# A change to a kernel

A Trainium2 kernel in raw Bass. Each change is traced through the code before it is run; then its result is given, and at the end why.

## The inputs

From the reference program:

~~~python
D_MODEL = 2048
BATCH = 1
SEQ = 512
DEPTH = 1
DEC_BATCH = 8
DEC_SEQ = 8
PAST_LEN = 2048
PAGE_SIZE = 128
ATT_WIDTH = D_MODEL // 2
SSM_WIDTH = D_MODEL - ATT_WIDTH
HEAD_DIM = 128
N_ATT_HEADS = ATT_WIDTH // HEAD_DIM
SSM_GROUP = 16
N_SSM_GROUPS = SSM_WIDTH // SSM_GROUP
SSM_STATE = 64
D_FF = 4 * D_MODEL
Q_BLOCK = 128
ALPHA = (2 * DEPTH) ** 0.25
BETA = (8 * DEPTH) ** -0.25
LN_EPS = 1e-5
N_MOD = 6
IN_COLS = 3 * ATT_WIDTH + N_ATT_HEADS + SSM_WIDTH
SCALE = HEAD_DIM ** -0.5
FORGET_BIAS_LO = 2.0
FORGET_BIAS_HI = 10.0
kernel_name = "fox_s5_parallel_heads_deepnorm_adaln_step"
~~~

The reference program's inputs, by name, type and shape:

~~~text
x_prompt: float32 [1, 512, 2048]
x_sample: float32 [8, 8, 2048]
c_prompt: float32 [1, 2048]
c_sample: float32 [8, 2048]
cache_k: float32 [1, 160, 128, 8, 128]
cache_v: float32 [1, 160, 128, 8, 128]
cache_logf: float32 [1, 160, 128, 8]
state_ssm_re: float32 [1, 8, 64, 64]
state_ssm_im: float32 [1, 8, 64, 64]
page_table: int32 [8, 16]
w_ada: float32 [1, 2048, 12288]
b_ada: float32 [1, 12288]
w_in: float32 [1, 2048, 4104]
b_f: float32 [1, 8]
w_o: float32 [1, 2048, 2048]
a_re: float32 [1, 64, 64]
a_im: float32 [1, 64, 64]
log_dt: float32 [1, 64]
b_re: float32 [1, 64, 64, 16]
b_im: float32 [1, 64, 64, 16]
c_re: float32 [1, 64, 16, 64]
c_im: float32 [1, 64, 16, 64]
d_skip: float32 [1, 64, 16]
w_glu: float32 [1, 64, 16, 32]
b_glu: float32 [1, 64, 32]
ln1_g: float32 [1, 2048]
ln1_b: float32 [1, 2048]
w_up: float32 [1, 2048, 8192]
w_down: float32 [1, 8192, 2048]
ln2_g: float32 [1, 2048]
ln2_b: float32 [1, 2048]
~~~

## The kernel

This version passes the check below. Parts that the changes do not touch are left out, as marked.

~~~python
import math
from contextlib import ExitStack
import concourse.bass as bass
from concourse import mybir
ALU = mybir.AluOpType
ACT = mybir.ActivationFunctionType
AX = mybir.AxisListType
F32 = mybir.dt.float32
F32R = mybir.dt.float32r
I32 = mybir.dt.int32
P = 128
D = 2048
KC = D // P
SEQ = 512
NB = 8
NQ = 8
NS = NB * NQ
NT = SEQ // P
TILES = NT + 1
H = 8
DH = 128
AW = H * DH
# ... lines 23 to 25 left out
G = 64
GC = 16
# ... lines 28 to 31 left out
GP = G // 2
# ... lines 33 to 36 left out
SCALE = DH ** -0.5
# ... lines 38 to 45 left out
NR = 3
NW = 3
GK = 2
CW = 512
# ... lines 50 to 61 left out
def program(nc, a, o):
    with ExitStack() as ctx:
        base = 16512
        end = 229368
        def at(name, shape, off, dt=F32):
            n = 4
            for s in shape[1:]:
                n *= s
            assert base + off + n <= end, (name, base + off + n, end)
            return nc.alloc_sbuf_tensor_at(name, shape, dt, offset=base + off)
# ... lines 72 to 92 left out
        def S(name):
            if name in REUSED:
                name = REUSED[name][0]
            if name not in sems:
                sems[name] = ctx.enter_context(nc.semaphore(name))
            return sems[name]
# ... lines 99 to 106 left out
        W0 = 20224
        ident = const("ident", [P, P])
# ... lines 109 to 113 left out
        ones = const("ones", [1, P])
# ... lines 115 to 120 left out
        logf = const("logf", [H, SEQ + NS])
# ... lines 122 to 129 left out
        SL = GK * CW * 4
# ... lines 131 to 134 left out
        X0 = W0 + (NR + 2 * NW + 3) * SL
# ... lines 136 to 139 left out
        ps = [ctx.enter_context(nc.psum_tensor(f"ps{i}", [P, 512], F32)) for i in range(8)]
# ... lines 141 to 160 left out
        qTs = at("qTs", [P, H, NS], R0 + 61440)
        kTs = at("kTs", [P, H, NS], R0 + 63488)
# ... lines 163 to 172 left out
        PJ = [("k", AW, 0), ("k", AW + CW, 1), ("q", 0, 0), ("q", CW, 1),
              ("v", 2 * AW, 0), ("v", 2 * AW + CW, 1), ("u", 3 * AW + H, 0), ("u", 3 * AW + H + CW, 1)]
        NGC = KC // GK
# ... lines 176 to 191 left out
        def split_act(e, g, gl, first, hid):
            e.wait_ge(*raw_count(g))
            if not first:
                e.wait_ge(S("w_used"), g - NW + 1)
            nc.scalar.activation(whi[gl % NW][:, :, :], rawt(g)[:, :, :], ACT.Copy).then_inc(S("w_hi"), 1)
        def split_dve(e, g, gl):
            e.wait_ge(S("w_hi"), g + 1)
            nc.vector.tensor_tensor(wlo[gl % NW][:, :, :], rawt(g)[:, :, :],
                                    whi[gl % NW][:, :, :].bitcast(F32), ALU.subtract).then_inc(S("w_lo"), 1)
# ... lines 201 to 204 left out
        def pe_chunk(e, c, g0, gl0, kinds, nk, hi, lo, sm, free, after=None, need=None, close=True, end=None,
                     tiles=range(TILES), where=bank):
            for gi in range(nk // GK if end is None else end):
                e.wait_ge(S("w_lo"), g0 + gi + 1)
                hw, lw = whi[(gl0 + gi) % NW], wlo[(gl0 + gi) % NW]
                for k2 in range(GK):
                    k = gi * GK + k2
                    for t in tiles:
# ... lines 213 to 231 left out
                        if t == tiles[-1] and k2 == GK - 1:
                            mm.then_inc(S("w_used"), 1)
# ... lines 234 to 237 left out
        def norm_dve(e, own, name, src, t, wait, rnd=0, dst=None, st=None):
# ... lines 239 to 252 left out
            dst = src[0:r, :] if dst is None else dst
# ... lines 254 to 286 left out
        def turn_keep(e, t):
            for i, (tt, q) in enumerate(GROUPS):
# ... lines 289 to 291 left out
                if t < NT:
                    dst, src = xv[:, 4 * q:4 * q + 4, t * P:t * P + P], ps[4 + i % 2][:, :].rearrange(
                        "p (k n) -> p k n", k=4)
                else:
                    dst, src = xsv[:, 8 * q:8 * q + 8, :], ps[4 + i % 2][:, :].rearrange("p (k n) -> p k n", k=8)
                nc.scalar.activation(dst, src, ACT.Copy).then_inc(S("a_val"), 1)
        def modulate(e, own, j):
# ... lines 299 to 312 left out
            for k in (4 * j + 1, 4 * j + 3):
                e.wait_ge(S("m_hi"), k + j + 1)
                nc.vector.tensor_tensor(xlo[:, k, :], xv[:, k, :], xhi[:, k, :].bitcast(F32),
                                        ALU.subtract).then_inc(S("m_low"), 1)
            e.wait_ge(S("m_hi"), 5 * j + 5)
            nc.vector.tensor_tensor(xsm[:, ks, NS:2 * NS], xsv[:, ks, :], xsm[:, ks, 0:NS].bitcast(F32),
                                    ALU.subtract).then_inc(S("m_low"), 1)
# ... lines 320 to 326 left out
        def modulate_low(e, k):
            e.wait_ge(S("m_hi"), k + k // 4 + 1)
            nc.gpsimd.tensor_tensor(xlo[:, k, :], xv[:, k, :], xhi[:, k, :].bitcast(F32),
                                    ALU.subtract).then_inc(S("m_lo"), 1)
# ... lines 331 to 367 left out
        def turn_pool(e, name, i):
            e.wait_ge(S(name + "_hi"), i + 1)
            nc.gpsimd.tensor_tensor(turn_dst(i, 1), turn_src(i), turn_dst(i, 0).bitcast(F32),
                                    ALU.subtract).then_inc(S(name + "_lo"), 1)
# ... lines 372 to 398 left out
        def gate_dma(e, ev):
# ... lines 400 to 404 left out
            cols = slice(q * CW, q * CW + CW)
            e.wait_ge(S("gate_row"), i + 1)
            e.dma_start(gate_d[i // 4, :, cols], gstage[:, i % 2, :]).then_inc(S(f"gate_out{i % 2}"), 16)
        def gate_prompt(half, cs):
            return gate_d[half, 0:1, cs].to_broadcast([P, cs.stop - cs.start])
        def gate_sample(half, cs):
            return gate_d[half, 1:1 + NB, cs].unsqueeze(1).to_broadcast([NB, NQ, cs.stop - cs.start])
        def ada_evac(e, own, ev):
            kind, m = ev
            i = gate_index(m)
            if kind == "turn":
# ... lines 416 to 420 left out
                nc.vector.tensor_tensor(m4, m4, badaT[:, x:x + 4].unsqueeze(2).to_broadcast([P, 4, 9]),
# ... lines 422 to 427 left out
        def ada_event_pe(e, ev):
            kind, m = ev
            i = gate_index(m)
            if kind == "turn":
# ... lines 432 to 436 left out
                for b in range(4):
                    mm = nc.tensor.transpose(ps[7][:, b * P:b * P + P], gpart[m % 2][:, b * P:b * P + P], ident[:, :])
# ... lines 439 to 441 left out
            for b in range(4):
                mm = nc.tensor.transpose(ps[7][0:1 + NB, b * P:b * P + P], modT[:, 4 * ORD[m] + b, :], ident[:, :])
# ... lines 444 to 461 left out
                ada_event_pe(e, ev)
        tok = at("tok", [64, 3, AW], X0)
        usb = at("usb", [P, 8, NQ, NB], X0 + 12288)
        lfo = at("lfo", [P, TILES, H], X0 + 14336)
# ... lines 466 to 472 stand in the diff
        psum_ = at("psum_", [P, 4 * H], X0 + 61568)
        prc = at("prc", [P, 4 * H], X0 + 61696)
        NGT = len(PJ) * NGC
        def p_sp(e):
            e.wait_ge(S("w_used"), NGT)
            e.wait_ge(S("fcum"), 1)
            for r in (0, 32):
                e.dma_start(nraw[r:r + H, :], nfc[:, 0:SEQ]).then_inc(S("bf_in"), 16)
            ada_ready(e)
            e.wait_ge(S("csum_out0"), 64)
            e.wait_ge(S("csum_out1"), 64)
            e.wait_ge(S("w_used"), NGT)
            for i, src in enumerate([qs_d, o["k_sample"][0].rearrange("b q h d -> (b q) (h d)"), us_d]):
                e.dma_start(tok[:, i, :], src).then_inc(S("tok_in"), 16)
            e.wait_ge(S("ust_out"), 128)
            for i, n in enumerate(["a_re", "a_im"]):
                e.dma_start(prmr[:, i, :], a[n][0].rearrange("(gp r) n -> gp (r n)", r=2)).then_inc(S("prm_in"), 16)
            e.dma_start(ldi[:, :], a["log_dt"]).then_inc(S("prm_in"), 16)
            e.dma_start(d32i[:, :], a["d_skip"][0].rearrange("(gp r) c -> gp (r c)", r=2)).then_inc(S("prm_in"), 16)
            for i in range(2):
                e.dma_start(bgi[:, i, :, :], a["b_glu"][0][:, i * GC:(i + 1) * GC].rearrange(
                    "(k r) e -> k r e", k=8)).then_inc(S("prm_in"), 16)
            for i, n in enumerate(["c_re", "c_im"]):
# ... lines 496 to 500 left out
            for i, n in enumerate(["b_re", "b_im"]):
                e.dma_start(bt[:, i, :, :], a[n][0].rearrange("(gp r) n c -> (r n) gp c", r=2)).then_inc(
                    S("bt_in"), 16)
            e.wait_ge(S("tok_ev"), 2)
            e.wait_ge(S("usb_out"), 128)
            e.wait_ge(S("lf_out"), 32)
            e.wait_ge(S("k_out0"), 32)
            e.wait_ge(S("k_out1"), 32)
            for s in range(T):
                e.dma_start(U[s * GC:s * GC + GC, :, :], u_d.rearrange("(g c) s j -> s c g j", c=GC)[s]).then_inc(
# ... lines 511 to 532 stand in the diff
            e.wait_ge(S("lfo"), 1)
            e.dma_start(o["logf_prompt"][0, 0].rearrange("(t p) h -> p t h", p=P), lfo[:, 0:NT, :]).then_inc(
                S("lf_out"), 16)
            e.dma_start(o["logf_sample"][0].rearrange("b q h -> (b q) h"), lfo[0:NS, NT, :]).then_inc(S("lf_out"), 16)
            for t in range(NT):
                e.wait_ge(S("kout"), 2 * t + 2)
                e.dma_start(o["k_prompt"][0, 0, t * P:t * P + P].rearrange("s h d -> s (h d)"),
                            kout[t][:, :]).then_inc(S(f"k_out{t % 2}"), 16)
# ... lines 541 to 546 left out
            sh = [P, GP, GC]
            kr, ki = (prm[:, i, :].unsqueeze(2).to_broadcast(sh) for i in (12, 13))
            for (dst, x1, x2, op) in ((0, 0, 1, ALU.subtract), (1, 1, 0, ALU.add)):
                own(nc.gpsimd.tensor_tensor(bb[:, dst], kr, bt[:, x1], ALU.mult))
                own(nc.gpsimd.tensor_tensor(bbt[:, :, :], ki, bt[:, x2], ALU.mult))
                ins = nc.gpsimd.tensor_tensor(bb[:, dst], bb[:, dst], bbt[:, :, :], op)
                if dst == 0:
# ... lines 554 to 557 left out
            e.wait_ge(S("cc"), 2)
            for i in range(2):
                done = ("Y_re", "Y_im")[i]
                for k in range(2):
                    gs = slice(GH * k, GH * k + GH)
                    sh = [P, GH, T, GC]
                    pr, pi = (P9[:, 1:, x, gs].rearrange("p t g -> p g t").unsqueeze(3).to_broadcast(sh)
                              for x in (0, 1))
                    cr, ci = (cc[:, x, gs, :].unsqueeze(2).to_broadcast(sh) for x in (0, 1))
                    y = Y[i][:, gs, 1:, :]
                    nc.gpsimd.tensor_tensor(y, (cr, ci)[i], pr, ALU.mult)
                    own(nc.gpsimd.tensor_tensor(ytmp[:, :, :, :], (ci, cr)[i], pi, ALU.mult))
# ... lines 570 to 600 stand in the diff
                for b in range(4):
# ... lines 602 to 612 stand in the diff
                    if h >= 1:
                        e.wait_ge(S("p_exp"), 4 * (h - 1) + i + 1)
                    nc.tensor.matmul(ps[i][:, 0:w], hsel[:, h, :], nhl[:, 0:w], start=True, stop=True)
                    nc.tensor.matmul(ps[i][:, 0:w], qT[:, h, i * P:i * P + P], kT[:, h, 0:w], start=False, stop=True,
                                     skip_group_check=True).then_inc(S("p_s"), 1)
            def turn(h):
                for i in range(NT):
                    n = 4 * h + i
                    e.wait_ge(S("p_n"), n + 1)
                    if n >= 2:
                        e.wait_ge(S("p_T"), n - 1)
                    for k in range(i + 1):
                        mm = nc.tensor.transpose(ps[4 + i % 2][:, k * P:k * P + P], pb[h % 2][:, i, k * P:k * P + P],
                                                 ident[:, :])
# ... lines 627 to 649 stand in the diff
                        mm.then_inc(S("c_T"), 1)
# ... lines 651 to 671 stand in the diff
                    e.wait_ge(S("p_s"), n + 1)
                    d = ps[i][:, i * P:i * P + P]
                    own(nc.vector.tensor_tensor(d, d, diag[:, :], ALU.add))
                    nc.vector.tensor_reduce(pmx[:, n:n + 1], ps[i][:, 0:(i + 1) * P], AX.X, ALU.max,
                                            negate=True).then_inc(S("p_mx"), 1)
            def inverses(h):
                for n in range(4 * h, 4 * h + NT):
                    e.wait_ge(S("p_exp"), n + 1)
# ... lines 680 to 688 stand in the diff
                    prm_angle(e, own)
                if h == 1:
                    prm_gain(e, own)
# ... lines 692 to 702 stand in the diff
                for i in tiles:
                    n = 4 * h + i
                    e.wait_ge(S("p_mx"), n + 1)
                    w = (i + 1) * P
                    nc.scalar.activation(pb[h % 2][:, i, 0:w], ps[i][:, 0:w], ACT.Exp, bias=pmx[:, n:n + 1],
# ... lines 708 to 719 left out
                                         ps[4 + i % 2][:, 0:(i + 1) * P].rearrange("p (k n) -> p k n", n=P),
                                         ACT.Copy).then_inc(S("p_T"), 1)
            exps(0, range(NT))
            shares(0)
# ... lines 724 to 736 stand in the diff
                        nc.scalar.activation(Y[i][:, :, 0, :], cT, ACT.Copy, scale=(1.0, -1.0)[i])
                        nc.scalar.activation(cc[:, i], cT, ACT.Copy, scale=(1.0, -1.0)[i]).then_inc(S("cc"), 1)
                if h == H - 1:
                    e.wait_ge(S("powers"), 1)
# ... lines 741 to 743 left out
                nc.scalar.activation(qT[:, h, :], ps[6 + h % 2][:, :], ACT.Copy).then_inc(S("p_o"), 1)
        kpad_d = scratch("kpad_d", (G, GC, 15 * GC))
        zs_d = scratch("zs_d", (AW, T, NJ))
        GH = GP // 2
        NX = GP // 2
        Y = [at(f"Y{i}", [P, GP, T + 1, GC], W0 + 18432 * i) for i in range(2)]
        Sj = at("Sj", [P, NJ, 2, GP], W0 + 36864)
        ytmp = at("ytmp", [P, GH, T, GC], W0 + 36864)
        bbt = at("bbt", [P, GP, GC], W0 + 119296)
        dd = at("dd", [32, GP, 32], W0 + 115200)
        expi = at("expi", [P, GP], R0 + 61056, I32)
        expw = at("expw", [P, 3, GP], R0 + 60672)
        Z = at("Z", [P, G, NJ], W0 + 36864)
        Hd = at("Hd", [P, 2, GP, NJ], W0 + 92160)
        craw = at("craw", [P, 2, 4, P], W0 + 36864)
        Kst = at("Kst", [32, GP, T * GC], W0 + 92160)
        Kbd = at("Kbd", [P, 2, GP, 32], W0 + 75776)
# ... lines 761 to 768 left out
        Hst = at("Hst", [P, NCH + 1, 2, GP], R0 + 16384)
        bb = at("bb", [P, 2, GP, GC], W0 + 111104)
        bt = at("bt", [P, 2, GP, GC], W0 + 40960)
        cc = at("cc", [P, 2, GP, GC], W0 + 115200)
        Mb = [at(f"Mb{i}", [P, 8, P], R0 + 33280 + 4096 * i) for i in range(3)]
        P9 = at("P9", [P, T + 1, 2, GP], R0 + 49664)
        PR = at("PR", [P, 2, GP, T], R0 + 56064)
        hs = at("hs", [P, 2, NB, GP], R0 + 47616)
        prm = at("prm", [P, 16, GP], R0 + 51968)
        rt = at("rt", [P, 2, 2, GP], R0 + 54016)
        prmr = at("prmr", [GP, 2, P], R0 + 54528)
        h0 = at("h0", [P, 2, NB, GP], R0 + 45568)
        bgi = at("bgi", [8, 2, 8, GC], R0 + 58112)
        bgT = at("bgT", [P, 2, 8], R0 + 59392)
        d32 = at("d32", [32, GP], R0 + 59776)
        d32i = at("d32i", [GP, 32], R0 + 59904)
        ldi = at("ldi", [1, G], R0 + 60032)
        eye16 = at("eye16", [32, GC], R0 + 60288)
        dT = at("dT", [32, GC], R0 + 60352)
        L16 = at("L16", [P, 2, GP], R0 + 60416)
# ... lines 789 to 795 stand in the diff
        assert pos[0] + 4096 <= W0
        selj = at("selj", [P, 32], FIN0)
        GW = 2 * NGP
        GK0 = GW + NX - 2
# ... lines 800 to 841 left out
        def p_done(e):
            e.wait_ge(S("p_o"), H)
            e.wait_ge(S("tok_ev"), 2)
# ... lines 845 to 848 left out
            e.wait_ge(S("ust_out"), 128)
            e.wait_ge(S("v_out"), 64)
        def s_sp(e):
# ... lines 852 to 854 left out
            for i, n in enumerate(["state_ssm_re", "state_ssm_im"]):
                for k in range(2):
                    e.dma_start(h0r[:, i, k, :], a[n][0, 4 * k:4 * k + 4].rearrange(
                        "b (gp r) n -> (b gp) (r n)", r=2)).then_inc(S("prm_in"), 16)
# ... lines 859 to 904 left out
            for i, n in enumerate(["ssm_re", "ssm_im"]):
# ... lines 906 to 908 left out
                e.dma_start(o[n + "_prompt"][0, 0].rearrange("(gp r) n -> gp (r n)", r=2),
                            hout[0:GP, i, 2, :]).then_inc(S("st_out"), 16)
# ... lines 911 to 920 left out
        def s_pe(e):
# ... lines 922 to 955 left out
            e.wait_ge(S("prm_in"), 160)
# ... lines 957 to 959 left out
            mm.then_inc(S("prm_T"), 1)
# ... lines 961 to 986 left out
            def states():
                e.wait_ge(S("hs"), 1)
                for i in range(2):
                    for k in range(2):
                        nc.tensor.transpose(ps[0][:, (2 * i + k) * P:(2 * i + k + 1) * P],
                                            hs[:, i, 4 * k:4 * k + 4, :].rearrange("p b g -> p (b g)"), ident[:, :])
                    mm = nc.tensor.transpose(ps[1][0:GP, i * P:i * P + P], Hst[:, NCH, i, :], ident[:, :])
# ... lines 994 to 996 left out
            def outputs(b):
# ... lines 998 to 1000 left out
                for q in range(4):
# ... lines 1002 to 1006 left out
                    for i in range(2):
                        for r in range(2):
                            rp = slice(r * 64, r * 64 + 64)
# ... lines 1010 to 1058 left out
        def x_part(e, own, b):
            gs = slice(2 * b, 2 * b + 2)
            sh = [P, 2, T, GC]
            side = b < XP
            tab = ps[3][:, :].rearrange("p (i g t) -> p i g t", i=2, g=GP) if side else PR
            pr, pi = (tab[:, k, gs, :].unsqueeze(3).to_broadcast(sh) for k in (0, 1))
            mid = [ps[2][:, i * 256:i * 256 + 256].rearrange("p (q t c) -> p q t c", q=2, t=T) if side else
                   (xtmp, xtmp2)[i][:, :, :, :] for i in (0, 1)]
            br, bi = (bb[:, k, gs, :].unsqueeze(2).to_broadcast(sh) for k in (0, 1))
# ... lines 1068 to 1076 left out
            nc.vector.tensor_tensor(xr_, xr_, mid[0], ALU.subtract).then_inc(S("X_re"), 1)
# ... lines 1078 to 1092 left out
            own(V.scalar_tensor_tensor(out, q, 1.0, expi[:, :].bitcast(F32), ALU.add, ALU.mult))
        (LDT, ARE, AIM, ARD, ANG, MAG, RED, K0, SIN, COS, DEN, NR_, KRE, KIM, T1, T2) = (
            prm[:, i, :] for i in range(16))
        LR, LI = P9[:, 1, 0, :], P9[:, 1, 1, :]
# ... lines 1097 to 1108 stand in the diff
            own(V.tensor_tensor(ARD, ARE, LDT, ALU.mult))
            own(V.tensor_tensor(ANG, AIM, LDT, ALU.mult))
            exp_to(own, MAG, ARD)
        def prm_angle(e, own):
# ... lines 1113 to 1128 left out
        def prm_gain(e, own):
            own(V.tensor_tensor(DEN, ARE, ARE, ALU.mult))
            own(V.tensor_tensor(T2, AIM, AIM, ALU.mult))
# ... lines 1132 to 1138 left out
            own(V.tensor_tensor(KRE, NR_, ARE, ALU.mult))
            own(V.tensor_tensor(T2, LI, AIM, ALU.mult))
            own(V.tensor_tensor(KRE, KRE, T2, ALU.add))
            own(V.tensor_tensor(KRE, KRE, DEN, ALU.mult))
            own(V.tensor_tensor(KIM, LI, ARE, ALU.mult))
            own(V.tensor_tensor(T2, NR_, AIM, ALU.mult))
            own(V.tensor_tensor(KIM, KIM, T2, ALU.subtract))
            V.tensor_tensor(KIM, KIM, DEN, ALU.mult).then_inc(S("gain"), 1)
            e.wait_ge(S("gain"), 1)
        def prm_powers(e, own):
            for k in range(2, T + 1):
                sh = [P, 2, GP]
                V.tensor_tensor(rt[:, 0], P9[:, k - 1], LR.unsqueeze(1).to_broadcast(sh), ALU.mult)
                own(V.tensor_tensor(rt[:, 1], P9[:, k - 1], LI.unsqueeze(1).to_broadcast(sh), ALU.mult))
                V.tensor_tensor(P9[:, k, 0], rt[:, 0, 0], rt[:, 1, 1], ALU.subtract)
# ... lines 1154 to 1157 left out
        def s_dve(e):
            own = owns["dve"]
            V = nc.vector
            V.tensor_reduce(selj[:, :], ident[:, :].rearrange("p (j i) -> p i j", j=4), AX.X, ALU.add).then_inc(
# ... lines 1162 to 1176 left out
            e.wait_ge(S("eye16"), 1)
            dsh = [32, GP, 32]
            V.tensor_tensor(dd[:, :, :], ident[0:32, 0:32].unsqueeze(1).to_broadcast(dsh),
                            d32[:, :].unsqueeze(2).to_broadcast(dsh), ALU.mult).then_inc(S("s_prm"), 1)
            e.wait_ge(S("prm_T"), 2)
            nc.vector.tensor_copy(h0[:, :, :, :].rearrange("p i b g -> p (i b g)"), ps[2][:, :]).then_inc(
                S("prm_ev"), 1)
            e.wait_ge(S("prm_ev"), 2)
            e.wait_ge(S("S_ev"), NX)
            own(V.memset(Hst[:, 0, :, :], 0.0))
            sh = [P, 2, GP]
            l8r, l8i = (P9[:, T, i, :].unsqueeze(1).to_broadcast(sh) for i in (0, 1))
            V.tensor_tensor(rt[:, 0], P9[:, T], l8r, ALU.mult)
            own(V.tensor_tensor(rt[:, 1], P9[:, T], l8i, ALU.mult))
            V.tensor_tensor(L16[:, 0], rt[:, 0, 0], rt[:, 1, 1], ALU.subtract)
# ... lines 1192 to 1194 left out
            full = [P, HC, GP]
            f8r, f8i = (P9[:, T, i, :].unsqueeze(1).to_broadcast(full) for i in (0, 1))
# ... lines 1197 to 1204 left out
            V.tensor_tensor(od[:, :, 0], od[:, :, 0], tmp[:, :, 0], ALU.subtract)
            own(V.tensor_tensor(od[:, :, 1], od[:, :, 1], tmp[:, :, 1], ALU.add))
            l16r, l16i = (L16[:, i].unsqueeze(1).to_broadcast(sh) for i in (0, 1))
            for j in range(0, NCH, 2):
# ... lines 1209 to 1211 left out
                V.tensor_tensor(Hst[:, j + 2, 0], rt[:, 0, 0], rt[:, 1, 1], ALU.subtract)
# ... lines 1213 to 1240 left out
            V.tensor_copy(hout[0:GP, :, 2, :], ps[1][0:GP, 0:2 * P].rearrange("p (i n) -> p i n", i=2)).then_inc(
# ... lines 1242 to 1249 left out
            V.tensor_tensor(pre[:, :, :], offs[:, :].unsqueeze(2).to_broadcast([P, H, PAGE]), pre[:, :, :],
                            ALU.subtract).then_inc(S("D"), 1)
# ... lines 1252 to 1259 left out
        def s_act(e):
# ... lines 1261 to 1299 left out
            def sigmoids(q):
                if q == 0:
                    e.wait_ge(S("h_out"), 3)
                for n in range(4 * q, 4 * q + 4):
# ... lines 1304 to 1306 left out
                    nc.scalar.activation(z, ps[6 * (n % 2) + 1][:, 0:GLN], ACT.Sigmoid,
                                         bias=bgT[:, 1, k:k + 1]).then_inc(S("sig"), 1)
# ... lines 1309 to 1317 left out
        RING = 12
        KTB = [0, 1, 5, 6]
        PTB = [7, 5]
        KG = PAST // 512
# ... lines 1322 to 1347 left out
        def page_list():
            keys = lambda i: [("cache_k", i // KG, i % KG * 4 + k, ("kturn_d", H * i + H)) for k in range(4)]
# ... lines 1350 to 1356 left out
        def cache_pages(e, ns):
            loads = page_list()
            e.wait_ge(S("pages_in"), 16)
            for n in ns:
# ... lines 1361 to 1364 left out
                if k < PAGES:
                    c = b * PAGES + k
                    r = e.value_load(pages[0:1, c:c + 1], min_val=0, max_val=NPOOL - 1)
                    dst, src = pg[n % RING][:, :], a[cache][0][bass.ds(r, 1)].rearrange("o p h d -> (o p) (h d)")
                else:
                    dst, src = pg[n % RING][0:NQ, :], o["v_sample"][0, b].rearrange("q h d -> q (h d)")
                e.dma_start(dst, src).then_inc(S(f"page{n % RING}"), 16)
# ... lines 1372 to 1401 left out
        def bias(e, b):
# ... lines 1403 to 1415 left out
            lo = slice(32, 32 + H)
            nc.gpsimd.tensor_tensor(dhl[lo, :], draw[lo, :], dhl[lo, :].bitcast(F32), ALU.subtract).then_inc(
                S("d_lo"), 1)
        def d_pe(e):
# ... lines 1420 to 1464 left out
            def values(b, xs):
# ... lines 1466 to 1472 left out
                def turn_p(k):
# ... lines 1474 to 1477 left out
                    nc.tensor.transpose(ps[PTB[m % 2]][0:rows, 0:P], sc[b % 2][:, k * P:k * P + rows],
                                        ident[:, :]).then_inc(S("pt_t"), 1)
# ... lines 1480 to 1696 left out
        def f_sp(e):
# ... lines 1698 to 1703 left out
            for i, t in enumerate(FT):
                dst = (o["y_prompt"][0, t * P:t * P + P] if t < NT else o["y_sample"].rearrange("b q d -> (b q) d"))
                for half in range(2):
                    cs = slice(half * (D // 2), (half + 1) * (D // 2))
                    e.wait_ge(S("y_row"), B("y_row") + 2 * i + half + 1)
                    e.dma_start(dst[:, cs], yt[0:tile_rows(t), t, cs]).then_inc(S("out"), 16)
            e.wait_ge(S("out"), 32 * TILES)
        def stream(e, split, chunks, evac, after=None):
# ... lines 1712 to 1724 left out
        def last_high(e, x):
            e.wait_ge(*raw_count(FG + x))
            e.wait_ge(S("w_used"), FUSED[x])
            nc.scalar.activation(FHI[x][:, :, :], raw[(FG + x) % NR][:, :, :], ACT.Copy).then_inc(S("w_hi"), 1)
        def last_low(e, x):
            e.wait_ge(S("w_hi"), FG + FS.index(x) + 1)
            nc.vector.tensor_tensor(FLO[x][:, :, :], raw[(FG + x) % NR][:, :, :], FHI[x][:, :, :].bitcast(F32),
                                    ALU.subtract).then_inc(S("w_lo"), 1)
# ... lines 1733 to 1736 left out
        def f_pool(e):
# ... lines 1738 to 1759 left out
            e.dma_start(brow[1][:, :], a["ln1_b"][:, D // 2:].to_broadcast([P, D // 2])).then_inc(S("gb_in"), 16)
            e.dma_start(grow[:, :], a["ln1_g"].to_broadcast([P, D])).then_inc(S("gb_in"), 16)
            e.dma_start(brow[0][:, :], a["ln1_b"][:, 0:D // 2].to_broadcast([P, D // 2])).then_inc(S("gb_in"), 16)
# ... lines 1763 to 1784 left out
            def last_rows():
                for n in range(1, 4):
                    gate_rows(n)
                e.wait_ge(S("w_used"), UP_END)
                e.dma_start(g2row[0][:, :], gate_prompt(1, slice(0, D))).then_inc(S("g2_in"), 16)
                e.dma_start(g2row[1][0:NS, :], gate_sample(1, slice(0, D))).then_inc(S("g2_in"), 16)
                e.dma_start(grow2[:, :], a["ln2_g"].to_broadcast([P, D])).then_inc(S("last_in"), 16)
                e.dma_start(brow2[:, :], a["ln2_b"].to_broadcast([P, D])).then_inc(S("last_in"), 16)
            for f in range(NF):
# ... lines 1794 to 1797 left out
                for i, t in enumerate(RT):
                    e.wait_ge(S("r_hi"), B("r_hi") + 4 * f + i + 1)
                    nc.gpsimd.tensor_tensor(rlo[f % 2][:, t, :], rv[f % 2][:, t, :],
                                            rhi[f % 2][:, t, :].bitcast(F32), ALU.subtract).then_inc(S("r_lo"), 1)
        def mix_part(i, lo):
            if i < 4:
                ks = slice(4 * i, 4 * i + 4)
                dst = (xhi, xlo)[lo][:, ks, :]
# ... lines 1806 to 1809 left out
            dst = xsm[:, 8 * i - 32:8 * i - 24, lo * NS:lo * NS + NS]
# ... lines 1811 to 1813 left out
        def mix_high(e, parts):
            for i in parts:
                dst, src = mix_part(i, 0)
                nc.scalar.activation(dst, src, ACT.Copy).then_inc(S("mix_hi"), 1)
        def mix_low(e, eng, parts, done):
            for i in parts:
                e.wait_ge(S("mix_hi"), B("mix_hi") + i + 1)
                dst, src = mix_part(i, 1)
                eng.tensor_tensor(dst, src, mix_part(i, 0)[0].bitcast(F32), ALU.subtract).then_inc(S(done), 1)
        def mix_ready(e):
            e.wait_ge(S("mix_lo_v"), B("mix_lo_v") + 6)
        def f_act(e):
# ... lines 1826 to 1829 left out
            def sample_low(ch):
                _, c, g0, ng, n = ch
                e.wait_ge(S("w_used"), g0 + ng)
                nc.scalar.activation(yt[0:NS, NT, n * CW:n * CW + CW], ps[bank_b(4, c)][64:128, :],
                                     ACT.Copy).then_inc(S("half"), 1)
            def evac_o(ch):
# ... lines 1836 to 1838 left out
                e.wait_ge(S("w_used"), g0 + ng)
# ... lines 1840 to 1872 left out
            def evac_f(ch):
                kind, c, g0, ng, x = ch
                e.wait_ge(S("w_used"), g0 + ng)
# ... lines 1876 to 1949 left out
        def f_pe(e):
# ... lines 1951 to 1977 left out
            for t in TB:
                acc = ps[bank_b(t, c)]
                for gi in range(ng - NW, ng):
# ... lines 1981 to 1995 left out
                    if t == NT:
                        mm.then_inc(S("w_used"), 1)
# ... lines 1998 to 2056 left out
        def f_dve(e):
# ... lines 2058 to 2124 left out
            def evac_tiles(ch, ts):
# ... lines 2126 to 2130 left out
                for t in ts:
# ... lines 2132 to 2139 left out
                    else:
                        if t == TA[-1]:
                            e.wait_ge(S("w_used"), g0 + ng)
# ... lines 2143 to 2212 left out
            def split_f(g):
                if g in TURN_AT:
                    f = TURN_AT[g]
                    e.wait_ge(S("rs_hi"), f + 1)
                    V.tensor_tensor(rsm[f % 2][:, :, NS:], ps[bank(0, up_chunk(f))][:, 0:4 * NS].rearrange(
                        "p (k n) -> p k n", k=4), rsm[f % 2][:, :, 0:NS].bitcast(F32), ALU.subtract).then_inc(
# ... lines 2219 to 2297 left out
        def _(e):
# ... lines 2299 to 2301 left out
            e.dma_start(bf[:, :], a["b_f"].rearrange("o h -> h o")).then_inc(S("bf_in"), 16)
# ... lines 2303 to 2332 left out
        def _(e):
# ... lines 2334 to 2370 left out
            nc.gpsimd.tensor_tensor(wfl[:, :, 0:H], wfr[:, :, :], wfh[:, :, 0:H].bitcast(F32),
                                    ALU.subtract).then_inc(S("wf"), 1)
# ... lines 2373 to 2376 left out
            for c, (kind, col, half) in enumerate(PJ):
                hs = slice(half * CW, half * CW + CW)
                e.wait_ge(S("csum"), c + 1)
                dst = {"q": qs_d, "u": us_d, "k": o["k_sample"][0].rearrange("b q h d -> (b q) (h d)"),
                       "v": o["v_sample"][0].rearrange("b q h d -> (b q) (h d)")}[kind]
                e.dma_start(dst[:, hs], csum[c % 2][:, :]).then_inc(S(f"csum_out{c % 2}"), 16)
                if kind == "u":
                    for t in range(NT):
                        e.wait_ge(S(f"out{t}"), c + 1)
                        r0 = half * CW + t * P
                        e.dma_start(u_d[r0:r0 + P, :, 0:NCH], ust[:, t, :, :]).then_inc(S("ust_out"), 16)
# ... lines 2388 to 2393 left out
            e.wait_ge(S("ust_out"), 128)
            e.wait_ge(S("csum_out0"), 64)
            e.wait_ge(S("csum_out1"), 64)
# ... lines 2397 to 2400 left out
        def evac(c, t, eng, kind, half):
            src = ps[bank(t, c)]
            if kind in "qk":
                dst = (qT if kind == "q" else kT)[:, half * 4 + t, :]
            elif kind == "u":
                dst = ust[:, t, :, :]
                src = src[:, :].rearrange("p (j s) -> p s j", s=T)
            else:
                dst = vtok[:, t, half * CW:half * CW + CW]
# ... lines 2410 to 2418 left out
        def _(e):
# ... lines 2420 to 2443 left out
            NGT = len(PJ) * NGC
            e.wait_ge(S("fcum"), 1)
            for g in range(NGT + LAG):
# ... lines 2447 to 2450 left out
                if g >= NGC + LAG - 1 and (g - LAG + 1) % NGC == 0:
                    c = (g - LAG + 1) // NGC - 1
                    kind, _, half = PJ[c]
                    e.wait_ge(S("w_used"), NGC * (c + 1))
# ... lines 2455 to 2457 left out
                    if kind == "u" and half == 1:
                        e.wait_ge(S("ust_out"), 64)
# ... lines 2460 to 2525 left out
        def _(e):
# ... lines 2527 to 2555 left out
            e.wait_ge(S("bf_in"), 16)
            own(nc.vector.tensor_scalar(logf[:, 0:SEQ], ps[6][0:H, :], bf[:, 0:1], None, ALU.add))
            own(nc.vector.tensor_scalar(logf[:, SEQ:], ps[7][0:H, 0:NS], bf[:, 0:1], None, ALU.add))
            nc.vector.tensor_tensor(logf[:, SEQ:], logf[:, SEQ:], ps[7][0:H, NS:2 * NS], ALU.add).then_inc(S("lg"), 1)
# ... lines 2560 to 2571 left out
            NGT = len(PJ) * NGC
            for g in range(NGT + LAG):
                if g >= 3 and ada_events(g - 3):
                    ada_evac(e, own, ada_events(g - 3))
                if g >= NGC + LAG - 1 and (g - LAG + 1) % NGC == 0:
# ... lines 2577 to 2581 left out
                    if kind == "u" and half == 1:
                        e.wait_ge(S("ust_out"), 64)
# ... lines 2584 to 2612 left out
~~~

## The check

Each version is built for the chip and then run in the instruction-level simulator with its race detector on. The run must end, and the outputs must be finite and agree with the reference within bounds. A version can fail by a data race, a semaphore race, a deadlock, NaN or inf, wrong values, a read of memory that it has not written, or a refusal by the build. The simulator fills memory that was never written with NaN and refuses most reads of bytes that still belong to an earlier tile.

## Change 1, to the kernel above

~~~diff
--- before.py
+++ after.py
@@ -466,7 +466,7 @@
         kout = [at(f"kout{i}", [P, AW], X0 + (16384, 20480, 0, 8192)[i]) for i in range(NT)]
         hsel = at("hsel", [40, H, P], X0 + 24576, F32R)
         nraw = at("nraw", [40, SEQ], X0 + 45056)
-        nhl = at("nhl", [40, SEQ], X0 + 4096, F32R)
+        nhl = at("nhl", [40, SEQ], W0 + 45056, F32R)
         pb = [at(f"pb{i}", [P, 4, 512], X0 + 28672 + 8192 * i) for i in range(2)]
         pT = [at(f"pT{i}", [P, 4, 512], X0 + 45056 + 8192 * i) for i in range(2)]
         pmx = at("pmx", [P, 4 * H], X0 + 61440)
@@ -511,22 +511,9 @@
                     S("U_in"), 16)
         def p_pool(e):
             own = owns["pool"]
-            e.wait_ge(S("w_used"), NGT)
-            own(nc.gpsimd.memset(hsel[:, :, :].bitcast(F32), 0.0))
-            for r in (0, 32):
-                own(nc.gpsimd.tensor_copy(hsel[r:r + H, :, :],
-                                          ident[r:r + H, r:r + H].unsqueeze(2).to_broadcast([H, H, P])))
             ada_ready(e)
             nc.gpsimd.tensor_tensor(eye16[:, :], ident[0:32, 0:16], ident[0:32, 16:32], ALU.add).then_inc(
                 S("eye16"), 1)
-            e.wait_ge(S("tokT"), 3)
-            own(nc.gpsimd.memset(nhl[:, :].bitcast(F32), 0.0))
-            e.wait_ge(S("bf_in"), 48)
-            lo = slice(32, 32 + H)
-            own(nc.gpsimd.tensor_copy(nhl[0:H, :], nraw[0:H, :]))
-            own(nc.gpsimd.tensor_copy(nhl[lo, :], nraw[lo, :]))
-            nc.gpsimd.tensor_tensor(nhl[lo, :], nraw[lo, :], nhl[lo, :].bitcast(F32), ALU.subtract).then_inc(
-                S("hsel"), 1)
             e.wait_ge(S("usb"), 1)
             for k in range(8):
                 e.dma_start(u_d[k * P:k * P + P, :, NCH:NJ], usb[:, k, :, :]).then_inc(S("usb_out"), 16)
@@ -570,31 +557,16 @@
                     nc.gpsimd.tensor_tensor(y, y, ytmp[:, :, :, :], (ALU.add, ALU.subtract)[i]).then_inc(S(done), 1)
                     e.wait_ge(S(done), k + 1)
         def p_pe(e):
-            e.wait_ge(S("tok_in"), 48)
             ada_ready(e)
             for t in range(NT):
                 e.wait_ge(S(f"out{t}"), len(PJ))
             e.wait_ge(S("csum"), len(PJ))
-            for i in range(3):
-                for b in range(8):
-                    mm = nc.tensor.transpose(ps[2 + i][:, b * 64:b * 64 + 64], tok[:, i, b * P:b * P + P],
-                                             ident[0:64, 0:64])
-                mm.then_inc(S("tokT"), 1)
-            e.wait_ge(S("prm_in"), 96)
-            e.wait_ge(S("eye16"), 1)
-            for i in range(2):
-                nc.tensor.transpose(ps[0][:, i * 32:i * 32 + 32], prmr[:, i, :], ident[0:GP, 0:GP])
-            nc.tensor.matmul(ps[0][:, 64:128], ones[:, :], ldi[:, :], start=True, stop=True)
-            nc.tensor.transpose(ps[0][0:32, 256:288], d32i[:, :], ident[0:GP, 0:GP])
-            for i in range(2):
-                mm = nc.tensor.transpose(ps[0][:, 128 + 8 * i:136 + 8 * i], bgi[:, i, :, :].rearrange("k r e -> k (r e)"),
-                                    ident[0:8, 0:8])
-            mm.then_inc(S("prm_T"), 1)
             e.wait_ge(S("fcum"), 1)
             for t in range(NT):
-                nc.tensor.transpose(ps[5][:, t * H:t * H + H], logf[:, t * P:t * P + P], ident[0:H, 0:H])
-            nc.tensor.transpose(ps[5][0:NS, NT * H:NT * H + H], logf[:, SEQ:], ident[0:H, 0:H]).then_inc(S("lfT"), 1)
-            for n in range(2 * NT):
+                nc.tensor.transpose(ps[4][:, 288 + t * H:288 + t * H + H], logf[:, t * P:t * P + P], ident[0:H, 0:H])
+            nc.tensor.transpose(ps[4][0:NS, 288 + NT * H:288 + NT * H + H], logf[:, SEQ:], ident[0:H, 0:H]).then_inc(
+                S("lfT"), 1)
+            def kturns(n):
                 t, hh = n // 2, n % 2
                 if n >= 2:
                     e.wait_ge(S("kout"), n - 1)
@@ -602,11 +574,8 @@
                     mm = nc.tensor.transpose(ps[6 + n % 2][:, b * P:b * P + P],
                                              kT[:, 4 * hh + b, t * P:t * P + P], ident[:, :])
                 mm.then_inc(S("kturn"), 1)
-            e.wait_ge(S("hsel"), 1)
-            e.wait_ge(S("tok_ev"), 2)
-            e.wait_ge(S("usb"), 1)
-            e.wait_ge(S("lfo"), 1)
-            e.wait_ge(S("prm_ev"), 1)
+            for n in range(NT):
+                kturns(n)
             def scores(h):
                 for i in range(NT):
                     w = (i + 1) * P
@@ -627,23 +596,50 @@
                     mm.then_inc(S("p_t"), 1)
             def values(h):
                 e.wait_ge(S("p_T"), 4 * h + 4)
+                if h >= 1:
+                    e.wait_ge(S("cc"), 2)
                 if h >= 2:
                     e.wait_ge(S("p_o"), h - 1)
-                else:
-                    e.wait_ge(S("cc"), h + 1)
+                if h == 0:
+                    e.wait_ge(S("kout"), 2 * NT)
                 for k in range(NT):
                     mm = nc.tensor.matmul(ps[6 + h % 2][:, k * P:SEQ], vtok[:, k, h * DH:h * DH + DH],
                                           pT[h % 2][:, k, k * P:SEQ], start=k == 0, stop=k == NT - 1,
                                           skip_group_check=True)
                 mm.then_inc(S("p_acc"), 1)
+            e.wait_ge(S("hsel"), 1)
             scores(0)
+            scores(1)
+            e.wait_ge(S("tok_in"), 48)
+            e.wait_ge(S("kout"), NT)
+            for i in range(3):
+                for b in range(8):
+                    mm = nc.tensor.transpose(ps[5 + i][:, b * 64:b * 64 + 64], tok[:, i, b * P:b * P + P],
+                                             ident[0:64, 0:64])
+                mm.then_inc(S("tokT"), 1)
+            e.wait_ge(S("prm_in"), 96)
+            e.wait_ge(S("eye16"), 1)
+            e.wait_ge(S("lfo"), 1)
+            for i in range(2):
+                nc.tensor.transpose(ps[4][:, i * 32:i * 32 + 32], prmr[:, i, :], ident[0:GP, 0:GP])
+            nc.tensor.matmul(ps[4][:, 64:128], ones[:, :], ldi[:, :], start=True, stop=True)
+            nc.tensor.transpose(ps[4][0:32, 256:288], d32i[:, :], ident[0:GP, 0:GP])
+            for i in range(2):
+                mm = nc.tensor.transpose(ps[4][:, 128 + 8 * i:136 + 8 * i], bgi[:, i, :, :].rearrange("k r e -> k (r e)"),
+                                    ident[0:8, 0:8])
+            mm.then_inc(S("prm_T"), 1)
+            e.wait_ge(S("tok_ev"), 2)
+            e.wait_ge(S("usb"), 1)
+            for n in range(NT, 2 * NT):
+                kturns(n)
+            e.wait_ge(S("prm_ev"), 1)
             for h in range(H):
-                if h + 1 < H:
+                if 1 <= h < H - 1:
                     scores(h + 1)
                 turn(h)
-                if h == 0:
+                if h == 1:
                     e.wait_ge(S("c_raw"), 256)
-                    e.wait_ge(S("kout"), 2 * NT)
+                    e.wait_ge(S("p_o"), 1)
                     for i in range(2):
                         for k in range(4):
                             mm = nc.tensor.transpose(ps[6 + i][:, k * P:k * P + P], craw[:, i, k, :], ident[:, :])
@@ -651,21 +647,34 @@
                 values(h)
         def p_dve(e):
             own = owns["dve"]
+            e.wait_ge(S("w_used"), NGT)
             ada_ready(e)
-            for i, dst in enumerate([qTs, kTs]):
-                e.wait_ge(S("tokT"), i + 1)
-                nc.vector.tensor_scalar(dst[:, :, :], ps[2 + i][:, :].rearrange("p (b n) -> p b n", b=8),
-                                        SCALE if i == 0 else 1.0, None, ALU.mult).then_inc(S("tok_ev"), 1)
-            e.wait_ge(S("tokT"), 3)
-            nc.vector.tensor_copy(usb[:, :, :, :], ps[4][:, :].rearrange("p (k b t) -> p k t b", k=8, b=NB)).then_inc(
-                S("usb"), 1)
-            e.wait_ge(S("lfT"), 1)
-            own(nc.vector.tensor_copy(lfo[:, 0:NT, :], ps[5][:, 0:NT * H].rearrange("p (t h) -> p t h", h=H)))
-            nc.vector.tensor_copy(lfo[0:NS, NT, :], ps[5][0:NS, NT * H:NT * H + H]).then_inc(S("lfo"), 1)
-            e.wait_ge(S("csum_out0"), 64)
-            e.wait_ge(S("csum_out1"), 64)
-            e.wait_ge(S("ust_out"), 128)
-            prm_rows(e)
+            own(nc.vector.memset(hsel[:, :, :].bitcast(F32), 0.0))
+            for r in (0, 32):
+                own(nc.vector.tensor_copy(hsel[r:r + H, :, :],
+                                          ident[r:r + H, r:r + H].unsqueeze(2).to_broadcast([H, H, P])))
+            own(nc.vector.memset(nhl[:, :].bitcast(F32), 0.0))
+            e.wait_ge(S("bf_in"), 48)
+            lo = slice(32, 32 + H)
+            own(nc.vector.tensor_copy(nhl[0:H, :], nraw[0:H, :]))
+            own(nc.vector.tensor_copy(nhl[lo, :], nraw[lo, :]))
+            nc.vector.tensor_tensor(nhl[lo, :], nraw[lo, :], nhl[lo, :].bitcast(F32), ALU.subtract).then_inc(
+                S("hsel"), 1)
+            def turned_rows():
+                e.wait_ge(S("lfT"), 1)
+                own(nc.vector.tensor_copy(lfo[:, 0:NT, :], ps[4][:, 288:288 + NT * H].rearrange("p (t h) -> p t h", h=H)))
+                nc.vector.tensor_copy(lfo[0:NS, NT, :], ps[4][0:NS, 288 + NT * H:288 + NT * H + H]).then_inc(S("lfo"), 1)
+                for i, dst in enumerate([qTs, kTs]):
+                    e.wait_ge(S("tokT"), i + 1)
+                    nc.vector.tensor_scalar(dst[:, :, :], ps[5 + i][:, :].rearrange("p (b n) -> p b n", b=8),
+                                            SCALE if i == 0 else 1.0, None, ALU.mult).then_inc(S("tok_ev"), 1)
+                e.wait_ge(S("tokT"), 3)
+                nc.vector.tensor_copy(usb[:, :, :, :], ps[7][:, :].rearrange("p (k b t) -> p k t b", k=8, b=NB)).then_inc(
+                    S("usb"), 1)
+                e.wait_ge(S("csum_out0"), 64)
+                e.wait_ge(S("csum_out1"), 64)
+                e.wait_ge(S("ust_out"), 128)
+                prm_rows(e)
             def maxima(h):
                 for i in range(NT):
                     n = 4 * h + i
@@ -680,9 +689,12 @@
                     nc.vector.reciprocal(prc[:, n:n + 1], psum_[:, n:n + 1]).then_inc(S("p_sum"), 1)
             maxima(0)
             inverses(0)
+            maxima(1)
+            turned_rows()
             prm_exp(e, own)
+            inverses(1)
             for h in range(H):
-                if h + 1 < H:
+                if 1 <= h < H - 1:
                     maxima(h + 1)
                     inverses(h + 1)
                 if h == 0:
@@ -692,11 +704,13 @@
                 if h == 2:
                     prm_powers(e, own)
         def p_act(e):
-            for n in range(2 * NT):
+            def keys(n):
                 t, hh = n // 2, n % 2
                 e.wait_ge(S("kturn"), n + 1)
                 nc.scalar.activation(kout[t][:, hh * 512:hh * 512 + 512], ps[6 + n % 2][:, :], ACT.Copy).then_inc(
                     S("kout"), 1)
+            for n in range(NT):
+                keys(n)
             def exps(h, tiles):
                 if h >= 2:
                     e.wait_ge(S("p_t"), 4 * (h - 1))
@@ -724,13 +738,16 @@
             for h in range(H):
                 if h + 1 < H:
                     exps(h + 1, (0, 1, 2))
+                if h == 0:
+                    for n in range(NT, 2 * NT):
+                        keys(n)
                 if h >= 2:
                     e.wait_ge(S("p_acc"), h - 1)
                 turned(h, range(NT))
                 if h + 1 < H:
                     exps(h + 1, (3,))
                     shares(h + 1)
-                if h == 0:
+                if h == 1:
                     for i in range(2):
                         e.wait_ge(S("c_T"), i + 1)
                         cT = ps[6 + i][:, :].rearrange("p (g c) -> p g c", g=GP)
@@ -789,7 +806,7 @@
         h0r = at("h0r", [P, 2, 2, P], R0 + 16384)
         hout = at("hout", [P, 2, 3, P], W0 + 118784)
         zr = at("zr", [P, 8, T, NJ], R0 + 16384)
-        XP = 4
+        XP = 8
         GLN = T * NJ // 2
         adw = [at(f"adw{i}", [P, GK, CW], R0 + 33280 + 4096 * i) for i in range(3)]
         gparw = [at(f"gparw{i}", [P, CW], pos[0] + 2048 * i) for i in range(2)]
@@ -1097,12 +1114,12 @@
         V = nc.vector
         def prm_rows(e):
             e.wait_ge(S("prm_T"), 1)
-            nc.vector.tensor_copy(LDT[0:64], ps[0][0:64, 64:128].rearrange("p (g r) -> p g r", r=2)[:, :, 0])
-            nc.vector.tensor_copy(LDT[64:128], ps[0][64:128, 64:128].rearrange("p (g r) -> p g r", r=2)[:, :, 1])
-            nc.vector.tensor_copy(ARE, ps[0][:, 0:32])
-            nc.vector.tensor_copy(AIM, ps[0][:, 32:64])
-            nc.vector.tensor_copy(bgT[:, :, :], ps[0][:, 128:144].rearrange("p (h k) -> p h k", h=2))
-            nc.vector.tensor_copy(d32[:, :], ps[0][0:32, 256:288]).then_inc(S("prm_ev"), 1)
+            nc.vector.tensor_copy(LDT[0:64], ps[4][0:64, 64:128].rearrange("p (g r) -> p g r", r=2)[:, :, 0])
+            nc.vector.tensor_copy(LDT[64:128], ps[4][64:128, 64:128].rearrange("p (g r) -> p g r", r=2)[:, :, 1])
+            nc.vector.tensor_copy(ARE, ps[4][:, 0:32])
+            nc.vector.tensor_copy(AIM, ps[4][:, 32:64])
+            nc.vector.tensor_copy(bgT[:, :, :], ps[4][:, 128:144].rearrange("p (h k) -> p h k", h=2))
+            nc.vector.tensor_copy(d32[:, :], ps[4][0:32, 256:288]).then_inc(S("prm_ev"), 1)
         def prm_exp(e, own):
             e.wait_ge(S("prm_ev"), 1)
             exp_to(own, LDT, LDT)
~~~

### Trace

1. Hunks in order.
- `nhl` moves from `X0 + 4096` to `W0 + 45056`.
- `p_pool` loses the `w_used` wait, the `hsel` and `nhl` builds, and its `tokT` and `bf_in` waits.
- `p_pe`: the `tok_in` wait, the `tokT` turns and the `prm_T` turns leave the front; `lfT` goes to `ps[4]` columns 288 to 328; `kturns` becomes a function, with n 0..3 first; a block of waits goes.
- `values`, and the order after it: `scores(0)`, `scores(1)`, `tokT` into `ps[5..7]`, `prm_T` into `ps[4]`, `kturns` 4..7; the `c_T` turns move from h=0 to h=1.
- `p_dve`: builds `hsel` and `nhl`; the evacuations become `turned_rows`, after `maxima(1)`; `inverses(1)` comes later.
- `p_act`: `keys` 4..7 go inside h=0; `cc` moves to h=1.
- `XP` goes from 4 to 8.
- `prm_rows` reads `ps[4]`.

2. Does the new `nhl` overlap anything live? SL = 2·512·4 = 4096 and X0 = W0 + 12·4096 = W0 + 49152, so `nhl` fills W0+45056..47104. `Y` ends at W0+36864, `craw` at 40960, `bt` at 45056, and `ytmp` (16·8·16·4 = 8192 bytes) at 45056. `Sj` and `Z` do cover it; `Z` has no printed writer, and `Sj`'s writes are not printed, though `S_ev` is awaited in `s_dve`. `p_done` waits for `p_o` at H, which follows the last score. Before this phase the bytes are the last of the weight slots. The DVE memset comes after `e.wait_ge(S("w_used"), NGT)` and `ada_ready(e)`; the body of `ada_ready` is left out. `bt` and `craw`, in the neighbouring slots, are loaded behind those two waits and others. No conflict is printed.

3. Are the new DVE builds legal and ordered? The memsets write fp32 views. The copies use partitions 0..7 and 32..39, with input and output starting alike. The subtract reads `nraw[lo]` and `nhl[lo]`, both from partition 32, hence one quadrant. Each step that feeds another is wrapped in `own`, and the Trainium skill's page on VectorE says that same-engine read-after-write needs such a wait. Rows 8..31 are zeroed before the 40-row matmul reads them. `bf_in` reaches 16 + 2·16 = 48. `nraw` shares bytes with `pT[0]`, but `scores(0)` waits for `hsel`, and `turned(0)` lies behind the scores. Closed.

4. What did Pool's removed `w_used` wait protect? It now writes `eye16` at R0+60288 after `ada_ready`. Earlier Pool code waits `csum` up to 8 in `e.wait_ge(S("csum"), c + 1)`, and the PJ chunk evacuations behind it wait `w_used` at NGC·(c+1), which is NGT at the last chunk. It also waits `csum_out0`, `csum_out1` and `ust_out` itself. The order survives. The dropped `tokT` wait only guarded `nhl` inside `tok`, and those bytes are no longer shared.

5. Do `kout` and `tok` collide? `tok` is X0..X0+12288; `kout[2]` is X0+0 and `kout[3]` X0+8192. `kturns` 0..3 fill only `kout[0]` and `kout[1]`, at X0+16384..24576, just below `hsel`. `keys` 4..7 wait `kturn` 5..8, whose transposes PE issues after the `tokT` turns; the Trainium skill's page on TensorE states that matmuls complete in program order. Thus `tok` has been read. `U` loads still wait `usb_out`, `lf_out` and both `k_out` counts.

6. PSUM, bank by bank.
- `ps[4]`: `lfT` is read by DVE, and PE waits `lfo` before `prmr` is turned into columns 0..64. `prm_rows` reads it, and PE waits `prm_ev` before `turn(0)`.
- `ps[5]`: `tok_ev` 2 precedes `turn(0)`.
- `ps[6]`, `ps[7]`: `tokT` waits `kout` 4; `kturns(4)` waits `tok_ev` 2 and `usb`; `values(0)` waits `kout` 8.
- Turns of `craw` at h=1 wait `p_o` 1, so `ps[6]` is out of head 0. `values(1)` waits `cc` 2 before it writes `ps[7]`. `values(2)` follows that wait and needs `p_o` 1; `values(3)` needs `p_o` 2.
- `ps[0..3]`: `scores(1)` waits `p_exp` 1..4, which follow `p_mx` through `exps(0)`.
Does the `start=True` matmul in `ps[4]` clear a live group? Nothing is accumulating there. Closed.

7. Deadlock at the start. PE: `kturns` 0..3 with ACT `keys` 0..3, then `hsel` from DVE. `scores(0)` leads to `maxima(0)`, `exps(0)` and `inverses(0)`, then `shares(0)`. `scores(1)` gets `p_exp` 1..4, and DVE `maxima(1)` gets `p_s` 5..8. DVE enters `turned_rows`: `lfT` is long done, `lfo` rises, then `tokT` 1..3. PE needs `tok_in` 48, `prm_in` 6·16 = 96 and `eye16`; none depends on later work. ACT does `exps(1, (0,1,2))` with `p_mx` 5..7, then waits for `kturn` 5. PE reaches it after `tok_ev` 2 and `usb`. It closes.

8. Does `inverses(1)` block anything? It waits `p_exp` 8, from ACT's `exps(1,(3,))` after `turned(0)`. `turned(0)` needs PE `turn(0)`, which needs `p_n` 1..4 and `prm_ev`. DVE gave `prm_ev` before `prm_exp`, hence before `inverses(1)`. `shares(1)` then gets `p_sum`. No cycle.

9. Heads 1, 4 and 7. At h=1 PE runs `scores(2)` (`p_exp` 5..8, available), `turn(1)`, then needs `c_raw` 256 and `p_o` 1. ACT gives `p_o` 1 at the end of h=0, after `values(0)`. ACT then needs `p_mx` 9..12 from `maxima(2)`, which DVE runs at its h=1, and `c_T` after `turned(1)`. It raises `cc` before it waits for `values(1)`. The `c_raw` loads precede SP's `tok_ev` wait. At h=4 PE, DVE and ACT all take head 5. At h=6 head 7 is taken, and h=7 takes none. Scores and maxima are each made once for 0..7.

10. Pool after the move: `usb`, `lfo`, `kout` 8, then `cc` 2 at h=1. None of the printed PE, DVE or ACT waits in heads 0 and 1 needs Pool beyond `eye16` and its earlier stores (`csum_out0`, `csum_out1`, `ust_out`), so the later `cc` closes no cycle through Pool. `ytmp` overwrites `craw` after `cc` 2, which follows the turns.

11. `prm_rows` writes `LDT`, `bgT` and `d32` in R0 still behind `csum_out0`, `csum_out1` and `ust_out`. `prm_exp` waits `prm_ev`. `prm_angle` and `prm_gain` keep their order after `prm_exp`.

12. `XP = 8`: is the side path valid for b = 4..7? `gs` reaches 14..16, inside 32. `tab` has 2·32·8 = 512 words, a full bank, independent of b. The table lies in PSUM and `br` in SBUF; the subtract takes only `mid[0]` from PSUM, if `xr_` is in SBUF, whose definition is left out. What PE does with `ps[2]` and `ps[3]` meanwhile stands in left-out lines 922 to 955. `h0` uses `ps[2]` at `prm_T` 2, at the top level of `s_pe`; its ordering against the side parts is not printed. No failure follows from what is printed.

13. Weighing. Waits, banks and byte ranges close in every printed hunk. The riskiest new access is the DVE memset of `nhl` in the old weight slot, closed by `w_used` at NGT with `ada_ready`, as far as printed. The residual doubt is `XP` against the unseen users of `ps[2]`, and `ada_ready`. The forecast is a pass.

Verdict before the run: it passes the check (chance of passing: 80 in 100).

### Result

The version passed the check. It also gave the right result on a Trainium2 chip.

## Why change 1 passed

A near version failed with a data race:

~~~text
PsumBankConflict: PSUM bank conflict (core 0): PE WRITE(ps4) and the earlier DVE READ(ps4) both use PSUM bank 4, partitions 0-31, and nothing orders them: the earlier instruction is DVE instruction #256 and engine PE is only synchronized with DVE instructions through #243.
Prior Instruction I-26317 : DVE TensorCopy wait:S[lfT]>=1 out=[dt.float32@lfo_110_set:[[40, 128], [1, 32]]] in=[dt.float32@ps4_set+288:[[512, 128], [1, 32]]]  update:S[dve_own]++1
[cut]
~~~

From that version to this one:

~~~diff
--- before.py
+++ after.py
@@ -620,4 +620,5 @@
             e.wait_ge(S("prm_in"), 96)
             e.wait_ge(S("eye16"), 1)
+            e.wait_ge(S("lfo"), 1)
             for i in range(2):
                 nc.tensor.transpose(ps[4][:, i * 32:i * 32 + 32], prmr[:, i, :], ident[0:GP, 0:GP])
@@ -632,5 +633,4 @@
             for n in range(NT, 2 * NT):
                 kturns(n)
-            e.wait_ge(S("lfo"), 1)
             e.wait_ge(S("prm_ev"), 1)
             for h in range(H):
~~~

The riskiest place is bank `ps[4]`. The change puts the turned log-f rows there (columns 288 to 328) and the parameter turns there too (`ps[4][:, i * 32:i * 32 + 32]`, from column 0). The columns are disjoint, but the bank and quadrants are shared. DVE reads the rows only in `turned_rows()`, after `maxima(1)`. `scores(1)` needs only `p_exp` from head 0, so PE can run ahead of that read.

`e.wait_ge(S("lfo"), 1)` before the `prmr` transposes keeps it right. The `lfo` increment sits on the second copy, and the first is wrapped in `own`, so both reads are done. There is no cycle: `scores(1)`, which `maxima(1)` needs, is issued before that wait.

The near version had this wait after `kturns` 4..7. It still covered `turn(0)`, but not the parameter turns. Its message names a PE write of `ps4` against the DVE TensorCopy from `ps4_set+288`, with PE synchronized only through #243 while the read is #256. The PE instruction is not named; likely it is the first `prmr` transpose.

The deciding rule is in the message (same bank, partitions 0-31, nothing orders them). The Trainium skill's PSUM page agrees: guard by bank and quadrant, not by address. This version also gave the right result on the chip; the near version on a chip is not run.

The trace in hindsight. Step 6 decided the case: "PE waits `lfo` before `prmr` is turned into columns 0..64" is the line that the near version lacked. Step 7 closes the deadlock that this wait could have made, since `lfo` rises before DVE awaits `prm_T`, which PE raises behind that wait.

Step 13 names the `nhl` memset as the riskiest access; the near run puts the risk in `ps[4]`.

Step 12 rested on left-out lines for `XP = 8`, as did step 2 for `ada_ready` and the `Sj` writes, step 4 for who raises `csum`, and step 8 for the body of `shares`. The pass settles those doubts for the simulator, and the chip run gave the right result.

To carry over. When two uses are moved into one PSUM bank, check that the later PE write waits for the other engine's read of that bank even if the columns are disjoint, and that the wait stands before the first such write rather than only before a later one.
